# Decoder step: forget-gated attention, gated recurrence, gated mixing, per-layer embedding

A Trainium2 kernel in Tile, and a series of changes to it. Each change is traced through the code, then its result is given.

The kernel normalises 1024 prompt rows and 64 sample rows, transposes them on the tensor engine, and splits activations and weights into high and low `F32R` parts so that three matmuls form most products. An opening phase computes the value and forget-gate projections for row blocks 0 and 1 while the eight `C_V` weight panels are still being loaded and split. Later phases run attention per head pair, a convolution with a gated recurrence per 128-channel panel, gated mixing of the two branches, and output projections with a final embedding product. Weight panels pass through the two-slot tags of `wpool`, and PSUM tiles through pools such as `mm`, `p1t` and `p1v`. Tile derives the semaphores and slot waits, while `tc.manual_schedule` keeps the tensor engine in code order, and the scalar and vector engines as well during the opening.

## The inputs

The reference program's inputs, by name, type and shape:

~~~text
x_prompt: float32 [1, 1024, 1024]
x_sample: float32 [1, 64, 1024]
p_prompt: float32 [1, 1, 1024, 256]
p_sample: float32 [1, 1, 64, 256]
cache_k: float32 [1, 1, 128, 16, 64]
cache_v: float32 [1, 1, 128, 16, 64]
cache_logf: float32 [1, 1, 128, 16]
state_h: float32 [1, 1, 1024]
state_conv: float32 [1, 1, 3, 1024]
w_in: float32 [1, 1024, 8208]
conv_w: float32 [1, 4, 1024]
conv_b: float32 [1, 1024]
w_rg_a: float32 [1, 16, 64, 64]
b_rg_a: float32 [1, 1024]
w_rg_x: float32 [1, 16, 64, 64]
b_rg_x: float32 [1, 1024]
a_param: float32 [1, 1024]
b_f: float32 [1, 16]
w_branch: float32 [1, 2, 1024, 1024]
w_o: float32 [1, 1024, 1024]
g_pre: float32 [1, 1024]
g_post: float32 [1, 1024]
w_ple_gate: float32 [1, 1024, 1024]
w_ple_proj: float32 [1, 256, 1024]
g_ple: float32 [1, 1024]
~~~

## The kernel

This version passes the check below. Parts that the changes do not touch are left out, as marked.

~~~python
from collections import deque
import concourse.bass as bass
import concourse.tile as tile
from concourse import mybir
F32 = mybir.dt.float32
F32R = mybir.dt.float32r
AF = mybir.ActivationFunctionType
ALU = mybir.AluOpType
AX = mybir.AxisListType
P = 128
D = 1024
KT = D // P
SEQ = 1024
DEC = 64
T = SEQ + DEC
NBLK = SEQ // P
PAST = 128
NH = 16
HD = 64
NP = NH // 2
PLE = 256
EPS = 1e-6
NEG = -1e30
C_XA, C_GA, C_Q, C_K, C_V, C_GB, C_FL, C_MA, C_MB = (
    0, 1024, 2048, 3072, 4096, 5120, 6144, 6160, 7184)
CH = [(0, 364), (364, 364), (728, 360)]
VCH = [(0, 346), (346, 346), (692, 348)]
W_SC = 1092
GC = 364
LAT_S0, LAT_S1, LAT_T, LAT_V = 2500.0, 3200.0, 2500.0, 1500.0
AHEAD = 4000
WAKE = 32
GA_EARLY = (1, 3, 5)
LN1P = [1.0 / 15, 1.0 / 13, 1.0 / 11, 1.0 / 9, 1.0 / 7, 1.0 / 5, 1.0 / 3]
class Pool:
    def __init__(self, tc, **kw):
        self.guard = tc.tile_pool(**kw)
        self.pool = self.guard.__enter__()
    def tile(self, *a, **kw):
        return self.pool.tile(*a, **kw)
    def close(self):
        self.guard.__exit__(None, None, None)
def hybrid_step(tc, a, o):
    nc = tc.nc
    PSUM = bass.MemoryType.PSUM
    act, dve, pool, pe, sp = nc.scalar, nc.vector, nc.gpsimd, nc.tensor, nc.sync
    def sb(name, bufs=1, side=None):
        kw = {"side": side} if side else {}
        return Pool(tc, name=name, bufs=bufs, reuse_waits="tile", **kw)
    def ps(name, bufs=1):
        return Pool(tc, name=name, bufs=bufs, space=PSUM, reuse_waits="tile")
    def f(ap):
        return ap.bitcast(F32)
    def copy_act(out, in_, scale=1.0):
        act.activation(out=out, in_=in_, func=AF.Copy, scale=scale)
    def sub(eng, out, in0, in1):
        eng.tensor_tensor(out=out, in0=in0, in1=in1, op=ALU.subtract)
    dram = Pool(tc, name="dram", bufs=1, space=bass.MemoryType.DRAM)
    d_rows = dram.tile([NH, 6, SEQ], F32, name="d_rows")
    d_cs = dram.tile([2, NH, PAST + DEC], F32, name="d_cs")
    d_ma = dram.tile([KT, P, T], F32, name="d_ma")
    d_mb = dram.tile([KT, P, T], F32, name="d_mb")
    d_y = dram.tile([NP, P, T], F32, name="d_y")
    d_gb = dram.tile([KT, P, T], F32, name="d_gb")
    d_ga = dram.tile([KT, P, T], F32, name="d_ga")
    d_mix = dram.tile([KT, P, T], F32, name="d_mix")
    cst = sb("cst")
    warm = cst.tile([P, 1], F32, name="warm")
    dve.memset(warm[:, :], 1.0)
    act.activation(out=warm[:, :], in_=warm[:, :], func=AF.Sqrt)
    ident = cst.tile([P, P], F32, name="ident")
    pool.memset(ident[:, :], 1.0)
    pool.affine_select(out=ident[:, :], in_=ident[:, :], compare_op=ALU.is_equal, fill=0.0,
                       base=0, pattern=[[-1, P]], channel_multiplier=1)
    mask = cst.tile([P, P], F32, name="mask")
# ... lines 76 to 78 left out
    mask_s = cst.tile([P, PAST + DEC], F32, name="mask_s")
# ... lines 80 to 84 left out
    head_of = cst.tile([2, P], F32, name="head_of")
# ... lines 86 to 90 left out
    ones = cst.tile([P, PAST + DEC], F32, name="ones")
    pool.memset(ones[:, :], 1.0)
    vt = cst.tile([P, 96], F32, name="vt")
    sp4 = cst.tile([P, KT], F32, name="sp4")
    nsp8 = cst.tile([P, KT], F32, name="nsp8")
    fin = cst.tile([P, 8, KT], F32, name="fin")
    small = sb("small", bufs=2)
    def tiny(n, name, w=1, tag=None):
        return small.tile([P, w], F32, name=name, tag=tag or name)[:n, :]
    def rstd_of(ss, out, scale, tmp=None):
        n = ss.shape[0]
        v, y, t = tmp or [tiny(n, f"r_{c}") for c in "vyt"]
        dve.tensor_scalar(out=v, in0=ss, scalar1=scale, scalar2=EPS, op0=ALU.mult, op1=ALU.add)
        act.activation(out=y, in_=v, func=AF.Sqrt)
        dve.reciprocal(out=y, in_=y)
        dve.tensor_tensor(out=t, in0=y, in1=y, op=ALU.mult)
        dve.tensor_tensor(out=t, in0=t, in1=v, op=ALU.mult)
        dve.tensor_scalar(out=t, in0=t, scalar1=-0.5, scalar2=1.5, op0=ALU.mult, op1=ALU.add)
        dve.tensor_tensor(out=out, in0=y, in1=t, op=ALU.mult)
    def half_log1p_exp_neg_abs(pl, x, w, name):
        e, s, q = (pl.tile([P, w], F32, name=f"{name}_{k}")[:, :] for k in "esq")
        dve.scalar_tensor_tensor(out=e, in0=x, scalar=-1.0, in1=x, op0=ALU.mult, op1=ALU.max)
        act.activation(out=e, in_=e, func=AF.Exp, scale=-1.0)
        dve.tensor_scalar(out=s, in0=e, scalar1=2.0, scalar2=None, op0=ALU.add)
        dve.reciprocal(out=s, in_=s)
# ... lines 116 to 122 left out
    def three(out, ah, al, bh, bl, start, stop):
        pe.matmul(out, ah, bh, start=start, stop=False)
        pe.matmul(out, ah, bl, start=False, stop=False)
        pe.matmul(out, al, bh, start=False, stop=stop)
    def passes(out, pairs):
        for i, ((ah, al), (bh, bl)) in enumerate(pairs):
            three(out, ah, al, bh, bl, i == 0, i == len(pairs) - 1)
    def passes_half(out, pairs):
        n = len(pairs)
        for i, (xhl, (bh, bl)) in enumerate(pairs):
            if i == 0:
                pe.matmul(out, xhl, bh, start=True, stop=False)
            pe.matmul(out[:DEC, :], xhl[:, :DEC], bl, start=False, stop=False)
            if i > 0:
                pe.matmul(out, xhl, bh, start=False, stop=(i == n - 1))
    def panel_steps(pl, wh, wl, xs, evac, chunks=CH):
        for c, (t0, n) in enumerate(chunks):
            acc = pl.tile([P, 512], F32, name="acc", tag="acc")
            for k in range(KT):
                three(acc[:, :n], wh[:, k, :], wl[:, k, :], xs[k][0][:, t0:t0 + n], xs[k][1][:, t0:t0 + n],
                      k == 0, k == KT - 1)
                if k == KT - 1:
                    evac(c, t0, n, acc[:, :n])
                yield
    def run(steps):
        for _ in steps:
            pass
    w_in = a["w_in"]
    w_br = a["w_branch"]
    order = tc.manual_schedule(engines={pe.engine})
    order.__enter__()
    wpool = sb("wpool", bufs=2)
    gates = deque([(w_in[:, c + k * P:c + (k + 1) * P], d[k]) for c, d in ((C_MA, d_ma), (C_MB, d_mb), (C_GB, d_gb))
                   for k in range(KT)])
    gates.extend((w_in[:, C_GA + k * P:C_GA + (k + 1) * P], d_ga[k]) for k in GA_EARLY)
    n_gates = len(gates)
    qk_left = deque(range(NP))
    branch_a = [("x", 0)]
    for k in range(KT):
        branch_a += [("x", k + 1)] if k + 1 < KT else []
        branch_a += [("g", k)] if k not in GA_EARLY else []
    later = deque([(w_in[:, (C_XA if t == "x" else C_GA) + k * P:][:, :P], (t, k)) for t, k in branch_a]
                  + [(w_br[i * D:(i + 1) * D, k * P:(k + 1) * P], (t, k)) for i, t in enumerate("ab") for k in range(KT)])
    may_project = [lambda p: p == 0]
    ahead = deque()
    def choose():
        if qk_left and may_project[0](qk_left[0]) and len(gates) <= n_gates - 2:
            p = qk_left.popleft()
            ks, qs_ = (w_in[:, c + p * P:c + (p + 1) * P] for c in (C_K, C_Q))
            return [(ks, ("k", p)), (qs_, ("q", p))]
        if gates:
            src, dst = gates.popleft()
            return [(src, ("r", dst))]
        if not qk_left and later:
            return [later.popleft()]
        return []
    def fetch(src, tag):
        raw = wpool.tile([P, KT, P], F32, name="wraw")
        tc.keep_in_program_order(sp.dma_start(raw[:, :, :], src.rearrange("(k p) n -> p k n", p=P)))
        ahead.append([tag, raw, None])
    chosen = deque()
    def look_ahead():
        while len(ahead) < 2:
            if not chosen:
                chosen.extend(choose())
            if not chosen:
                return
            fetch(*chosen.popleft())
    def split_next(eng):
        if ahead and ahead[0][2] is None:
            raw = ahead[0][1]
            wh = wpool.tile([P, KT, P], F32R, name="wh")
            wl = wpool.tile([P, KT, P], F32R, name="wl")
            copy_act(wh[:, :, :], raw[:, :, :])
            sub(eng, wl[:, :, :], raw[:, :, :], f(wh[:, :, :]))
            ahead[0][2] = (wh, wl)
    def panel(eng=None):
        look_ahead()
        if not ahead:
            return None
        split_next(eng or dve)
        tag, _, w = ahead.popleft()
        look_ahead()
        split_next(eng or dve)
        return tag, w
    def spill(dst, t0, n, z):
        s = wpool.tile([P, GC], F32, name="st")
        copy_act(s[:, :n], z)
        act.dma_start(dst[:, t0:t0 + n], s[:, :n])
    mm = ps("mm", bufs=2)
    xpool = sb("xpool")
    XH = [xpool.tile([P, 4, T], F32R, name=f"xh{g}") for g in range(2)]
    XL = [xpool.tile([P, 4, T], F32R, name=f"xl{g}") for g in range(2)]
    xs = [(XH[k // 4][:, k % 4, :], XL[k // 4][:, k % 4, :]) for k in range(KT)]
    p1t = ps("p1t", bufs=2)
    p1v = ps("p1v", bufs=4)
    p1 = sb("p1")
    flp = sb("flp", side="right")
    fl = flp.tile([P, NBLK + 1, NH], F32, name="fl")
    lp = flp.tile([P, NH], F32, name="lp")
    g_pre = p1.tile([P, D], F32, name="g_pre")
    bf = p1.tile([P, NH], F32, name="bf")
    x_src = [(a["x_prompt"][b * P:(b + 1) * P, :], P, b * P) for b in range(NBLK)]
    x_src.append((a["x_sample"], DEC, SEQ))
    wvh = p1.tile([P, KT, 1040], F32R, name="wvh")
    wvl = p1.tile([P, KT, 1040], F32R, name="wvl")
    wf_raw = p1.tile([P, KT, NH], F32, name="wf_raw")
    xsl = p1.tile([P, KT, P], F32R, name="xsl")
    x_in = []
    x_nm = {}
    def load_x(b):
        src, n, _ = x_src[b]
        t = p1.tile([P, D], F32, name="x_in", tag="x_in", bufs=2)
        sp.dma_start(t[:n, :], src)
        x_in.append(t)
    raws = {}
    def load_wv(k):
        if k in (3, 4):
            raw = wpool.tile([P, KT, P], F32, name="wraw").rearrange("p k n -> p (k n)")
        else:
            raw = p1.tile([P, D], F32, name="wv_raw", tag="wv_raw", bufs=3)
        sp.dma_start(raw[:, :], w_in[k * P:(k + 1) * P, C_V:C_V + D])
        raws[k] = raw
    def split_wv(k):
        raw = raws.pop(k)
        copy_act(wvh[:, k, :D], raw[:, :])
        c = VCH[-1][0] if k else 0
        if k:
            sub(dve, wvl[:, k, :c], raw[:, :c], f(wvh[:, k, :c]))
        sub(pool, wvl[:, k, c:D], raw[:, c:], f(wvh[:, k, c:D]))
    def square_x(b):
        _, n, t0 = x_src[b]
        x = x_in[b]
        xn = p1.tile([P, D], F32, name="xn", tag="xn", bufs=1)
        ss = tiny(n, "ss")
        act.activation(out=xn[:n, :], in_=x[:n, :], func=AF.Square, accum_out=ss)
        x_nm[b] = xn, ss
    def rstd_x(b):
        r = tiny(x_src[b][1], "r_r")
        rstd_of(x_nm[b][1], r, 1.0 / D)
        x_nm[b] = x_nm[b][0], r
    def scale_x(b):
        _, n, _ = x_src[b]
        x = x_in[b]
        xn, r = x_nm[b]
        for c in (slice(0, D // 2), slice(D // 2, D)):
            dve.scalar_tensor_tensor(out=xn[:n, c], in0=x[:n, c], scalar=r, in1=g_pre[:n, c],
                                     op0=ALU.mult, op1=ALU.mult)
        x_nm[b] = xn
    def norm_x(b):
        square_x(b)
        rstd_x(b)
        scale_x(b)
    def turn_x(b):
        _, n, t0 = x_src[b]
        xn = x_nm.pop(b)
        for g in range(2):
            tp = p1t.tile([P, 4, P], F32, name="tp", tag="tp")
            for j in range(4):
                k = 4 * g + j
                pe.transpose(tp[:, j, :n], xn[:n, k * P:(k + 1) * P], ident[:n, :n])
            h, l = XH[g][:, :, t0:t0 + n], XL[g][:, :, t0:t0 + n]
            copy_act(h, tp[:, :, :n])
            sub(dve, l, tp[:, :, :n], f(h))
            if n == DEC:
                pool.tensor_copy(xsl[:, 4 * g:4 * g + 4, :DEC], f(h))
                pool.tensor_copy(xsl[:, 4 * g:4 * g + 4, DEC:], f(l))
    load_x(0)
    load_wv(0)
    sp.dma_start(g_pre[:, :], a["g_pre"].partition_broadcast(P))
    sp.dma_start(wf_raw[:, :, :], w_in[:, C_FL:C_FL + NH].rearrange("(k p) n -> p k n", p=P))
    load_wv(1)
    load_x(1)
    for k in range(2, KT):
        load_wv(k)
    act.dma_start(bf[:, :], a["b_f"].partition_broadcast(P))
    wake = p1t.tile([P, 512], F32, name="wake", tag="tp")
    for _ in range(WAKE):
        pe.transpose(wake[:, :P], ident[:, :], ident[:, :])
    opening = tc.manual_schedule(engines={act.engine, dve.engine})
    opening.__enter__()
    square_x(0)
    rstd_x(0)
    split_wv(0)
    scale_x(0)
    turn_x(0)
    copy_act(wvh[:, :, D:], wf_raw[:, :, :])
    sub(pool, wvl[:, :, D:], wf_raw[:, :, :], f(wvh[:, :, D:]))
    split_wv(1)
    square_x(1)
    rstd_x(1)
    split_wv(2)
    scale_x(1)
    split_wv(3)
    split_wv(4)
    load_x(2)
    load_x(3)
    sp.dma_start(lp[:, :], a["cache_logf"])
    vec = p1.tile([96, P], F32, name="vec")
    at = 0
    for name in ("conv_w", "conv_b", "b_rg_a", "b_rg_x", "a_param", "state_h", "state_conv"):
        n = a[name].shape[0]
        sp.dma_start(vec[at:at + n, :], a[name])
        at += n
    V_CW, V_CB, V_BA, V_BX, V_AP, V_H0, V_HIST = 0, 32, 40, 48, 56, 64, 72
    pool.memset(fl[:, NBLK, :], 0.0)
    def weights(k, c):
        c0, w = VCH[c]
        return wvh[:, k, c0:c0 + w], wvl[:, k, c0:c0 + w]
    def evac_v(b, c, acc):
        _, n, t0 = x_src[b]
        v_out = o["v_prompt"][t0:t0 + n, :] if b < NBLK else o["v_sample"]
        c0, w = VCH[c]
        wv = min(w, D - c0)
        v_sb = p1.tile([P, VCH[-1][1]], F32, name="v_sb", tag="v_sb", bufs=2)
        copy_act(v_sb[:n, :wv], acc[:n, :wv])
        if b == NBLK:
            lo = p1.tile([DEC, VCH[-1][1]], F32, name="v_lo", tag="v_lo", bufs=1)
            copy_act(lo[:, :w], acc[DEC:, :w])
            dve.tensor_tensor(out=v_sb[:n, :wv], in0=acc[:n, :wv], in1=lo[:, :wv], op=ALU.add)
        act.dma_start(v_out[:, c0:c0 + wv], v_sb[:n, :wv])
        if wv < w:
            dve.tensor_tensor(out=fl[:n, b, :], in0=acc[:n, wv:w], in1=bf[:n, :], op=ALU.add)
            if b == NBLK:
                dve.tensor_tensor(out=fl[:n, b, :], in0=fl[:n, b, :], in1=lo[:, wv:w], op=ALU.add)
    pair = [[p1v.tile([P, 512], F32, name="vacc", tag="vacc") for _ in VCH]]
    pair.append([p1v.tile([P, 512], F32, name="vacc", tag="vacc"),
                 mm.tile([P, 512], F32, name="acc", tag="acc"), mm.tile([P, 512], F32, name="acc", tag="acc")])
    def rows(b, ks):
        for k in ks:
            xh, xl = (t[:, b * P:(b + 1) * P] for t in xs[k])
            for p in range(3):
                for c, (_, w) in enumerate(VCH):
                    wh, wl = weights(k, c)
                    pe.matmul(pair[b][c][:, :w], xl if p == 2 else xh, wl if p == 1 else wh,
                              start=(k == 0 and p == 0), stop=(k == KT - 1 and p == 2))
    rows(0, range(4))
    turn_x(1)
    for k in (5, 6, 7):
        split_wv(k)
    opening.__exit__(None, None, None)
    rows(0, [4])
    rows(1, range(5))
    norm_x(2)
    rows(0, (5, 6, 7))
    for c in range(3):
        evac_v(0, c, pair[0][c])
    rows(1, [5])
    turn_x(2)
    rows(1, (6, 7))
    for c in range(3):
        evac_v(1, c, pair[1][c])
    for b in range(2, NBLK + 1):
        _, n, t0 = x_src[b]
        if b + 1 <= NBLK:
            norm_x(b + 1)
            if b + 2 <= NBLK:
                load_x(b + 2)
        for c, (_, w) in enumerate(VCH):
            acc = p1v.tile([P, 512], F32, name="vacc", tag="vacc")
            if b < NBLK:
                passes(acc[:, :w], [((xs[k][0][:, t0:t0 + P], xs[k][1][:, t0:t0 + P]), weights(k, c))
                                    for k in range(KT)])
            else:
# ... lines 387 to 390 left out
        if b == 2:
            vt_p = p1t.tile([P, 4, P], F32, name="vt_p", tag="tp")
            pe.transpose(vt_p[:, 0, :96], vec[:, :], ident[:96, :96])
            dve.tensor_copy(vt[:, :], vt_p[:, 0, :96])
        if b == NBLK - 2:
            look_ahead()
            split_next(dve)
    p1.close()
    p1b = sb("p1b")
    tri = p1b.tile([P, P], F32, name="tri")
# ... lines 401 to 406 left out
    lf = p1b.tile([P, NBLK + 1, NH], F32, name="lf")
# ... lines 408 to 412 left out
    def gate_panel():
        (_, dst), w = panel()
        run(panel_steps(mm, *w, xs, lambda c, t0, n, z: spill(dst, t0, n, z)))
    gate_panel()
    nb = NBLK * NH
    cum_p = p1t.tile([P, 512], F32, name="cum_p", tag="tp")
    pe.matmul(cum_p[:, :nb], tri[:, :], lf2[:, :nb], start=True, stop=True)
    tot_p = p1v.tile([P, 512], F32, name="tot_p", tag="vacc")
    pe.matmul(tot_p[:, :nb], ones[:, :P], lf2[:, :nb], start=True, stop=True)
    cs_p = p1v.tile([P, 512], F32, name="cs_p", tag="vacc")
    pe.matmul(cs_p[:, :NH], tri[:, :], lp[:, :], start=True, stop=True)
    cs_p2 = p1v.tile([P, 512], F32, name="cs_p2", tag="vacc")
    pe.matmul(cs_p2[:DEC, :NH], ones[:, :DEC], lp[:, :], start=True, stop=False)
    pe.matmul(cs_p2[:DEC, :NH], tri[:DEC, :DEC], lf[:DEC, NBLK, :], start=False, stop=True)
    off = p1b.tile([P, NBLK, NH], F32, name="off")
    dve.memset(off[:, 0, :], 0.0)
    for b in range(1, NBLK):
        dve.tensor_tensor(out=off[:, b, :], in0=tot_p[:, (b - 1) * NH:b * NH], in1=off[:, b - 1, :], op=ALU.add)
    cum = p1b.tile([P, NBLK, NH], F32, name="cum")
    cum2 = cum.rearrange("p b h -> p (b h)")
    dve.tensor_tensor(out=cum2, in0=cum_p[:, :nb], in1=off.rearrange("p b h -> p (b h)"), op=ALU.add)
    cs = p1b.tile([P, 2, NH], F32, name="cs")
# ... lines 435 to 437 left out
    for half in range(2):
        ct = p1t.tile([P, 512], F32, name="ct", tag="tp")
        for j in range(4):
            pe.transpose(ct[:NH, j * P:(j + 1) * P], cum[:, half * 4 + j, :], ident[:, :])
        cr = p1b.tile([NH, 6, 512], F32R, name="cr", tag="cr", bufs=2)
        copy_act(cr[:, 4, :], ct[:NH, :])
        sub(dve, cr[:, 5, :], ct[:NH, :], f(cr[:, 4, :]))
        dve.tensor_scalar(out=cr[:, 0:2, :], in0=f(cr[:, 4:6, :]), scalar1=-1.0, scalar2=None, op0=ALU.mult)
        for j in (2, 3):
            for q in range(4):
                pool.tensor_copy(cr[:, j, q * P:(q + 1) * P], ones[:NH, :P])
        sp.dma_start(d_rows[:, :, half * 512:(half + 1) * 512], f(cr[:, :, :]))
    cs_t = p1v.tile([P, 512], F32, name="cs_t", tag="vacc")
    pe.transpose(cs_t[:NH, :PAST], cs[:, 0, :], ident[:, :])
    pe.transpose(cs_t[:NH, PAST:PAST + DEC], cs[:DEC, 1, :], ident[:DEC, :DEC])
    cs_r = p1b.tile([NH, 2, PAST + DEC], F32, name="cs_r")
# ... lines 454 to 458 left out
    neg = p1b.tile([P, KT], F32, name="neg")
# ... lines 460 to 471 left out
    qs = p2.tile([P, P], F32, name="qs")
    pool.memset(qs[:, :], 0.0)
    diag = [tuple(p2.tile([P, 512], F32R, name=f"diag{i}{s}") for s in "hl") for i in range(2)]
# ... lines 475 to 481 left out
    def spent(ns):
        now[0] += ns
    def project_k(p):
        for j in range(2):
            h = 2 * p + j
            t = {n: p2.tile([P, SEQ], F32R, name=n, tag=n, bufs=3) for n in ("q1", "q2", "k1", "k2")}
# ... lines 488 to 490 left out
        k_t[p] = p2.tile([P, T], F32, name="k_t", tag="k_t", bufs=1)
        def evac(c, t0, n, z):
            m = min(n, SEQ - t0)
            copy_act(k_t[p][:, t0:t0 + n], z)
            for j in range(2):
                t, zj = heads[2 * p + j], z[j * HD:(j + 1) * HD, :m]
                copy_act(t["k1"][:HD, t0:t0 + m], zj)
                sub(dve, t["k2"][:HD, t0:t0 + m], zj, f(t["k1"][:HD, t0:t0 + m]))
            if c == len(CH) - 1:
                for j in range(2):
                    t = heads[2 * p + j]
                    sp.dma_start(f(t["k1"][HD:, :]), f(t["k1"][:HD, :]))
        return evac
    def project_q(p):
        def evac(c, t0, n, z):
            m = min(n, SEQ - t0)
            for j in range(2):
# ... lines 508 to 541 left out
    def load_v(p):
        raw = p2.tile([P, NBLK, P], F32, name="v_raw", tag="v_raw", bufs=1)
        sp.dma_start(raw[:, :, :], o["v_prompt"][:, p * P:(p + 1) * P].rearrange("(b q) d -> q b d", q=P))
        for j in range(2):
            vv = p2.tile([P, NBLK, 2, HD], F32R, name="vv", tag="vv", bufs=3)
            src = raw[:, :, j * HD:(j + 1) * HD]
            pool.tensor_copy(vv[:, :, 0, :], src)
            sub(pool, vv[:, :, 1, :], src, f(vv[:, :, 0, :]))
            heads_v[2 * p + j] = vv
    heads_v = {}
    smp = {}
    def load_sample(p):
        cols = slice(p * P, (p + 1) * P)
        L = PAST + DEC
        t = {n: p2.tile(s, F32, name=n, tag=n, bufs=1) for n, s in
             (("kc", [P, P]), ("vc", [P, P]), ("vn", [DEC, P]), ("ckr", [2, L]), ("cqr", [1, P]))}
        sp.dma_start(t["kc"][:, :], a["cache_k"][:, cols])
        sp.dma_start(t["vc"][:, :], a["cache_v"][:, cols])
        sp.dma_start(t["vn"][:, :], o["v_sample"][:, cols])
        sp.dma_start(t["ckr"][:, :], d_cs[1, 2 * p:2 * p + 2, :])
        sp.dma_start(t["cqr"].rearrange("o (h t) -> o h t", h=2), d_cs[0:1, 2 * p:2 * p + 2, PAST:])
        smp[p] = t
    def scores(h, q2, par, pr):
# ... lines 565 to 569 left out
        s = p2s.tile([P, 1024 if big else 512], F32, name="s2" if big else "s1", tag="s2" if big else "s1")
# ... lines 571 to 596 left out
    def turn(u, g, q2, pr):
        tp = p2t.tile([P, 512], F32, name="tp2", tag="tp2")
# ... lines 599 to 604 left out
        else:
            th = p2.tile([P, 512], F32R, name="th", tag="th", bufs=2)
            tl = p2.tile([P, 512], F32R, name="tl", tag="tl", bufs=2)
# ... lines 608 to 616 left out
    def values(u, g, h, q2):
        vv = heads_v[h]
        if g == 0:
            pvs[u] = p2v.tile([P, 512], F32, name="pv", tag="pv")
# ... lines 621 to 629 left out
        if g == q2:
            lo = p2.tile([HD, 256], F32, name="lo", tag="lo", bufs=1)
            y = p2.tile([HD, 256], F32, name="y", tag="y", bufs=2)
# ... lines 633 to 636 left out
    def keys_out(p, g):
        bs = range(4 * g, min(4 * g + 4, NBLK + 1))
        tp = p2t.tile([P, 512], F32, name="tpk", tag="tp2")
        st = p2.tile([P, 512], F32, name="k_st", tag="k_st", bufs=1)
# ... lines 641 to 652 left out
    LS = PAST + DEC
    def sample_keys(p):
        t = smp[p]
        t["ks"] = p2.tile([P, LS], F32, name="ks", tag="ks", bufs=1)
        tp = p2t.tile([P, 512], F32, name="tps", tag="tp2")
        pe.transpose(tp[:, :P], t["kc"][:, :], ident[:, :])
        spent(109.0)
        copy_act(t["ks"][:, :PAST], tp[:, :P])
        pool.tensor_copy(t["ks"][:, PAST:], k_t[p][:, SEQ:])
    def sample_scores(p):
        t = smp[p]
        s = p2s.tile([P, 512], F32, name="s1", tag="s1")
# ... lines 665 to 672 left out
        pr = t["pr"] = p2.tile([P, LS], F32, name="prs", tag="prs", bufs=1)
# ... lines 674 to 676 left out
    def sample_turn(p):
        t = smp[p]
        pr = t["pr"]
        tp = p2t.tile([P, 512], F32, name="tps2", tag="tp2")
        pe.transpose(tp[:, :P], pr[:, :PAST], ident[:, :])
        pe.transpose(tp[:DEC, P:2 * P], pr[:, PAST:], ident[:, :])
        spent(218.0)
        pt = t["pt"] = p2.tile([P, 2, P], F32, name="pts", tag="pts", bufs=1)
        copy_act(pt[:, 0, :], tp[:, :P])
        copy_act(pt[:DEC, 1, :], tp[:DEC, P:2 * P])
    def sample_values(p):
        t = smp.pop(p)
        pv = p2v.tile([P, 512], F32, name="pvs", tag="pv")
        pe.matmul(pv[:, :P], t["vc"][:, :], t["pt"][:, 0, :], start=True, stop=False)
        pe.matmul(pv[:, :P], t["vn"][:, :], t["pt"][:DEC, 1, :], start=False, stop=True)
        spent(440.0)
        ys = p2.tile([P, DEC], F32, name="ys", tag="ys", bufs=1)
        for j in range(2):
            js = slice(j * HD, (j + 1) * HD)
            dve.tensor_copy(ys[js, :], pv[js, js])
        sp.dma_start(d_y[p][:, SEQ:], ys[:, :])
    units = [(h, q2) for h in range(NH) for q2 in (0, 3, 1, 2)]
    U = len(units)
    UP = 8
# ... lines 701 to 723 left out
    def ready(step):
# ... lines 725 to 738 left out
        if kind == "st":
            return max(due[("ss", x, 0)], t_free[0]) if ("ss", x, 0) in done else None
        if kind == "v":
            if ("t", x, i) not in done:
# ... lines 743 to 745 left out
    def go(step):
        kind, x, i = step
        if kind == "s":
            h, q2 = units[x]
            big = q2 >= 2
            if i == 0:
                prs[x] = [p2.tile([P, 1024 if big else 512], F32, name="pb" if big else "pm",
# ... lines 753 to 756 left out
            due[step] = now[0] + LAT_S1 + 3.0 * n
        elif kind == "ss":
            sample_scores(x)
            s_free["s1"] = now[0] + LAT_S0 + 400.0
# ... lines 761 to 787 left out
    def buffers_free(p):
        return p == 0 or all(x in done for x in (("s", UP * (p - 1) + 3, 1), ("ss", p - 1, 0), ("ko", p - 1, 2)))
    may_project[0] = lambda p: p == 0 or ("s", UP * (p - 1), 0) in done
    load_v(0)
    load_sample(0)
    fill = filler()
    while s_q or t_q or v_q:
        best = None
        for q in (s_q, v_q, t_q):
            if q:
                at = ready(q[0])
                if at is not None and at <= now[0]:
                    best = q
                    break
        if best is not None:
            go(best.popleft())
        elif not next(fill, False):
            at, best = min((r, i) for i, r in ((i, ready(q[0])) for i, q in enumerate((s_q, v_q, t_q)) if q)
                           if r is not None)
            now[0] = max(now[0], at)
    run(fill)
    p2v.close()
    p2t.close()
    p2s.close()
    p2.close()
    mm.close()
    mm = ps("mm8", bufs=8)
    ypool = sb("ypool", side="right")
    ya = [(ypool.tile([P, T], F32R, name=f"yah{k}"), ypool.tile([P, T], F32R, name=f"yal{k}")) for k in range(KT)]
    p3 = sb("p3")
    xps, us, gws = {}, {}, {}
    def cv(v, k):
        return vt[:, v + k:v + k + 1]
    def recur_in(k):
        raw = wpool.tile([P, GC], F32, name="st")[:, :2 * P].rearrange("p (i n) -> p i n", i=2)
        gh = p3.tile([P, 2, P], F32R, name="g_h")
        gl = p3.tile([P, 2, P], F32R, name="g_l")
        pool.memset(raw[:, :, :], 0.0)
        for i, name in enumerate(("w_rg_a", "w_rg_x")):
            for j in range(2):
                js = slice(j * HD, (j + 1) * HD)
                sp.dma_start(raw[js, i, js], a[name][2 * k + j])
        xp = p3.tile([P, W_SC + 3], F32, name="xp")
        pool.memset(xp[:, 0:3], 0.0)
        pool.memset(xp[:, W_SC + 2:W_SC + 3], 0.0)
        hist = vt[:, V_HIST:V_HIST + 24].rearrange("p (j k) -> p j k", k=KT)
        pool.tensor_copy(xp[:, SEQ + 3:SEQ + 6], hist[:, :, k])
        def evac(c, t0, n, z):
            m = min(n, SEQ - t0)
            copy_act(xp[:, t0 + 3:t0 + 3 + m], z[:, :m])
            if m < n:
                copy_act(xp[:, SEQ + 6:SEQ + 6 + DEC], z[:, m:n])
        tag, w = panel()
        assert tag == ("x", k)
        run(panel_steps(mm, *w, xs, evac))
        xps[k] = xp, raw, gh, gl
    def convolve(k):
        xp, raw, gh, gl = xps.pop(k)
        copy_act(gh[:, :, :], raw[:, :, :])
        sub(pool, gl[:, :, :], raw[:, :, :], f(gh[:, :, :]))
        pool.tensor_copy(fin[:, 0:3, k], xp[:, SEQ:SEQ + 3])
        pool.tensor_copy(fin[:, 3:6, k], xp[:, W_SC - 1:W_SC + 2])
        u = p3.tile([P, W_SC], F32, name="u")
        dve.tensor_scalar(out=u[:, :], in0=xp[:, 0:W_SC], scalar1=cv(V_CW, k), scalar2=cv(V_CB, k),
                          op0=ALU.mult, op1=ALU.add)
        for tap in range(1, 4):
            dve.scalar_tensor_tensor(out=u[:, :], in0=xp[:, tap:tap + W_SC], scalar=cv(V_CW + tap * KT, k),
                                     in1=u[:, :], op0=ALU.mult, op1=ALU.add)
        uh = p3.tile([P, W_SC], F32R, name="uh")
        ul = p3.tile([P, W_SC], F32R, name="ul", tag="ul")
        copy_act(uh[:, :], u[:, :])
        sub(dve, ul[:, :], u[:, :], f(uh[:, :]))
        us[k], gws[k] = (u, uh, ul), (gh, gl)
    def recur(k):
        col = slice(k, k + 1)
        (u, uh, ul), (gh, gl) = us.pop(k), gws.pop(k)
        r = p3.tile([P, W_SC], F32, name="r")
        x = p3.tile([P, W_SC], F32, name="x")
        for i, dst, bias in ((1, x, V_BX), (0, r, V_BA)):
            for c in range(3):
                cs_ = slice(c * GC, (c + 1) * GC)
                acc = mm.tile([P, 512], F32, name="gacc", tag="acc")
                three(acc[:, :GC], gh[:, i, :], gl[:, i, :], uh[:, cs_], ul[:, cs_], True, True)
                act.activation(out=dst[:, cs_], in_=acc[:, :GC], func=AF.Sigmoid, bias=cv(bias, k))
        e = p3.tile([P, W_SC], F32, name="e")
        act.activation(out=e[:, :], in_=r[:, :], func=AF.Exp, scale=nsp8[:, col])
        act.activation(out=r[:, :], in_=r[:, :], func=AF.Tanh, scale=sp4[:, col])
        pool.tensor_tensor(out=x[:, :], in0=x[:, :], in1=u[:, :], op=ALU.mult)
        q = p3.tile([P, W_SC], F32, name="q")
        act.activation(out=q[:, :], in_=r[:, :], func=AF.Sqrt)
        dve.scalar_tensor_tensor(out=r[:, :], in0=e[:, :], scalar=1.0, in1=r[:, :], op0=ALU.add, op1=ALU.mult)
        dve.tensor_scalar(out=r[:, :], in0=r[:, :], scalar1=-1.0, scalar2=1.0, op0=ALU.mult, op1=ALU.add)
# ... lines 880 to 888 left out
    def own_gate(k):
        sg = silus[k] = p3.tile([P, T], F32, name="sg")
        def evac(c, t0, n, z):
            c_ = slice(t0, t0 + n)
            act.activation(out=sg[:, c_], in_=z, func=AF.Sigmoid)
            dve.tensor_tensor(out=sg[:, c_], in0=z, in1=sg[:, c_], op=ALU.mult)
        if k in GA_EARLY:
            sp.dma_start(sg[:, :], d_ga[k])
            for t0, n in CH:
                s = wpool.tile([P, GC], F32, name="st")
                act.activation(out=s[:, :n], in_=sg[:, t0:t0 + n], func=AF.Sigmoid)
                dve.tensor_tensor(out=sg[:, t0:t0 + n], in0=s[:, :n], in1=sg[:, t0:t0 + n], op=ALU.mult)
            return
        tag, w = panel()
        assert tag == ("g", k)
        run(panel_steps(mm, *w, xs, evac))
    def recur_out(k):
        e, sg = states.pop(k), silus.pop(k)
        dve.tensor_tensor(out=sg[:, :SEQ], in0=e[:, :SEQ], in1=sg[:, :SEQ], op=ALU.mult)
        dve.tensor_tensor(out=sg[:, SEQ:], in0=e[:, SEQ + 3:SEQ + 3 + DEC], in1=sg[:, SEQ:], op=ALU.mult)
        copy_act(ya[k][0][:, :], sg[:, :])
        sub(dve, ya[k][1][:, :], sg[:, :], f(ya[k][0][:, :]))
    class Held:
        def __init__(self, want, xs):
            got, self.w = panel()
            assert got == want
            self.xs = xs
            self.accs = [mm.tile([P, 512], F32, name="held", tag="acc") for _ in CH]
        def part(self, ks, evac=None):
            for c, (t0, n) in enumerate(CH):
                for k in ks:
                    three(self.accs[c][:, :n], self.w[0][:, k, :], self.w[1][:, k, :],
                          self.xs[k][0][:, t0:t0 + n], self.xs[k][1][:, t0:t0 + n], k == 0, k == KT - 1)
                if evac:
                    evac(c, t0, n, self.accs[c][:, :n])
    recur_in(0)
    convolve(0)
# ... lines 926 to 945 left out
    yb = [tuple(ybpool.tile([P, T], F32R, name=f"yb{i}{k}") for i in "hl") for k in range(KT)]
    p4 = sb("p4", bufs=2)
    def branch_b(k):
        t = p4.tile([P, T], F32, name="yb_in")
        z = p4.tile([P, T], F32, name="gb_in")
        s = p4.tile([P, T], F32, name="gb_s", bufs=1)
        sp.dma_start(t[:, :], d_y[k])
        sp.dma_start(z[:, :], d_gb[k])
        act.activation(out=s[:, :], in_=z[:, :], func=AF.Sigmoid)
        pool.tensor_tensor(out=t[:, :], in0=t[:, :], in1=z[:, :], op=ALU.mult)
        dve.tensor_tensor(out=t[:, :], in0=t[:, :], in1=s[:, :], op=ALU.mult)
        h, l = yb[k]
        copy_act(h[:, :], t[:, :])
        sub(dve, l[:, :], t[:, :], f(h[:, :]))
    def gate_in(pl, src):
        g = pl.tile([P, T], F32, name="gate", tag="gate", bufs=2)
        sp.dma_start(g[:, :], src)
        act.activation(out=g[:, :], in_=g[:, :], func=AF.Sigmoid)
        return g
    g_next = gate_in(p4, d_ma[0])
    for of in range(KT):
# ... lines 967 to 969 left out
        def evac_a(c, t0, n, z):
            s = wpool.tile([P, GC], F32, name="st")
            dve.tensor_tensor(out=s[:, :n], in0=z, in1=g[:, t0:t0 + n], op=ALU.mult)
            sp.dma_start(d_mix[of][:, t0:t0 + n], s[:, :n])
# ... lines 974 to 980 left out
        if of == 2:
            ft_p = mm.tile([P, 512], F32, name="ft_p", tag="acc")
            pe.transpose(ft_p[:64, :P], fin.rearrange("p s k -> p (s k)"), ident[:, :])
            ft = p4.tile([64, P], F32, name="ft", bufs=1)
# ... lines 985 to 991 left out
    NQ = 4
    QW = D // NQ
# ... lines 994 to 996 left out
    mix = [tuple(mxpool.tile([P, T], F32R, name=f"mx{i}{of}") for i in "hl") for of in range(KT)]
    def mix_in(of):
        g = gate_in(p5, d_mb[of])
        m = p5.tile([P, T], F32, name="ma_in", tag="ma_in", bufs=2)
        sp.dma_start(m[:, :], d_mix[of])
        return g, m
    def quarter(pl, raws, src, q):
        wh = pl.tile([P, KT, QW], F32R, name="wqh", tag="wqh")
        wl = pl.tile([P, KT, QW], F32R, name="wql", tag="wql")
        for i in range(2):
            ks_ = slice(4 * i, 4 * i + 4)
            raw = raws.tile([P, KT, P], F32, name="wraw", tag="wraw", bufs=2).rearrange("p (k a) n -> p k (a n)", a=2)
            sp.dma_start(raw, src[4 * i * P:(4 * i + 4) * P, q * QW:(q + 1) * QW].rearrange("(k p) n -> p k n", p=P))
            copy_act(wh[:, ks_, :], raw)
            sub(dve, wl[:, ks_, :], raw, f(wh[:, ks_, :]))
        return wh, wl
    m_next = mix_in(0)
    wo = []
    for of in range(KT):
# ... lines 1016 to 1018 left out
        def evac_b(c, t0, n, z):
            s = wpool.tile([P, GC], F32, name="st")
            c_ = slice(t0, t0 + n)
            dve.tensor_tensor(out=s[:, :n], in0=z, in1=g[:, c_], op=ALU.mult)
            dve.tensor_tensor(out=s[:, :n], in0=s[:, :n], in1=ma_[:, c_], op=ALU.add)
            copy_act(mix[of][0][:, c_], s[:, :n])
            sub(dve, mix[of][1][:, c_], s[:, :n], f(mix[of][0][:, c_]))
# ... lines 1026 to 1038 left out
    hs = [hpool.tile([P, D], F32, name=f"h{b}") for b in range(NBLK + 1)]
    ssq = hpool.tile([P, NBLK + 1, NQ], F32, name="ssq")
    pool.memset(ssq[DEC:, NBLK, :], 1.0)
    rs6 = hpool.tile([P, 4, NBLK + 1], F32, name="rs6")
    g_post = hpool.tile([P, D], F32, name="g_post")
    sp.dma_start(g_post[:, :], a["g_post"].partition_broadcast(P))
    wo.append(quarter(wq, p6, a["w_o"], 1))
    mxs = p6.tile([P, KT, P], F32R, name="mxs")
# ... lines 1047 to 1051 left out
    def load_pin(b):
        _, n, t0 = x_src[b]
        pin = pins[b] = tpool.tile([P, PLE], F32, name="pe_in", tag="pe_in", bufs=2)
        sp.dma_start(pin[:n, :], a["p_prompt"][t0:t0 + n, :] if b < NBLK else a["p_sample"])
    def turn_h(b, pl, psum):
        n = x_src[b][1]
        pin = pins.pop(b)
        th = pl.tile([P, 10, P], F32R, name="hth", tag="hth")
        tl = pl.tile([P, 10, P], F32R, name="htl", tag="htl")
        for g in range(3):
            ks_ = range(4 * g, min(4 * g + 4, 10))
            tp = psum.tile([P, 4, P], F32, name="tp7", tag="acc")
# ... lines 1064 to 1073 left out
    def rstd_post(b0, b1):
        v, y, t, r = (rs6[:, i, b0:b1] for i in range(4))
        dve.tensor_reduce(out=r, in_=ssq[:, b0:b1, :], axis=AX.X, op=ALU.add)
        rstd_of(r, r, 1.0 / D, (v, y, t))
    x_res = {}
    def load_res(b, pl):
        src, n, _ = x_src[b]
        x = x_res[b] = pl.tile([P, D], F32, name="x6", tag="x6")
        sp.dma_start(x[:n, :], src)
    def post_norm(b):
        n = x_src[b][1]
        hb, x = hs[b][:n, :], x_res.pop(b)
        dve.scalar_tensor_tensor(out=hb, in0=hb, scalar=rs6[:n, 3, b:b + 1], in1=g_post[:n, :],
                                 op0=ALU.mult, op1=ALU.mult)
        dve.tensor_tensor(out=hb, in0=hb, in1=x[:n, :], op=ALU.add)
# ... lines 1089 to 1092 left out
    for q in range(NQ):
# ... lines 1094 to 1102 left out
        for b in range(NBLK + 1):
            _, n, t0 = x_src[b]
            acc = mm.tile([P, 512], F32, name="acc6", tag="acc")
# ... lines 1106 to 1110 left out
            else:
                passes_half(acc[:, :QW], [(mxs[:, k, :], pairs[k]) for k in range(KT)])
                lo = p6.tile([DEC, QW], F32, name="lo6")
                copy_act(lo[:, :], acc[DEC:, :QW])
                dve.tensor_tensor(out=hs[b][:n, qc], in0=acc[:n, :QW], in1=lo[:, :], op=ALU.add)
            jk = p6.tile([P, QW], F32, name="junk", tag="junk", bufs=1)
# ... lines 1117 to 1131 left out
    pr_raw = p7.tile([P, 2, D], F32, name="pr_raw", bufs=1)
    wph = p7.tile([P, 2, D], F32R, name="wph", bufs=1)
    wpl = p7.tile([P, 2, D], F32R, name="wpl", bufs=1)
# ... lines 1135 to 1138 left out
    g_ple = p7.tile([P, D], F32, name="g_ple", bufs=1)
    sp.dma_start(g_ple[:, :], a["g_ple"].partition_broadcast(P))
    load_res(B7[3], p7)
    def product(b, acc, k0, pairs):
        th, tl = ops[b]
        _, n, _ = x_src[b]
        if n == P:
            passes(acc, [((th[:, k0 + k, :], tl[:, k0 + k, :]), w) for k, w in enumerate(pairs)])
            return acc
        passes_half(acc, [(th[:, k0 + k, :], w) for k, w in enumerate(pairs)])
        lo = p7.tile([DEC, QW], F32, name="lo7")
        copy_act(lo[:, :], acc[DEC:, :])
        dve.tensor_tensor(out=lo[:, :], in0=acc[:n, :], in1=lo[:, :], op=ALU.add)
        return lo
    def gate_q(b, ple, q):
        n = x_src[b][1]
        acc = mm.tile([P, 512], F32, name="acc7", tag="acc")
        z = product(b, acc[:, :QW], 0, [(wg[q][0][:, k, :], wg[q][1][:, k, :]) for k in range(KT)])
        act.activation(out=ple[:n, q * QW:(q + 1) * QW], in_=z[:n, :], func=AF.Sigmoid)
    def proj_q(b, ple, q):
        n = x_src[b][1]
        qc = slice(q * QW, (q + 1) * QW)
        acc = mm.tile([P, 512], F32, name="acc7p", tag="acc")
        z = product(b, acc[:, :QW], KT, [(wph[:, k, qc], wpl[:, k, qc]) for k in range(2)])
        return lambda: dve.tensor_tensor(out=ple[:n, qc], in0=z[:n, :], in1=ple[:n, qc], op=ALU.mult)
    def y_out(b):
        _, n, t0 = x_src[b]
        return o["y_prompt"][t0:t0 + n, :] if b < NBLK else o["y_sample"]
    def finish(b, ple):
        n = x_src[b][1]
        pb = ple[:n, :]
        for q in range(NQ):
            proj_q(b, ple, q)()
        jk = p7.tile([P, D], F32, name="junk7", bufs=1)
        ss, r = tiny(n, "ss"), tiny(n, "r_r")
        act.activation(out=jk[:n, :], in_=pb, func=AF.Square, accum_out=ss)
        rstd_of(ss, r, 1.0 / D)
        dve.scalar_tensor_tensor(out=pb, in0=pb, scalar=r, in1=g_ple[:n, :], op0=ALU.mult, op1=ALU.mult)
        dve.tensor_tensor(out=pb, in0=pb, in1=hs[b][:n, :], op=ALU.add)
        sp.dma_start(y_out(b), pb)
    ples = [None] * len(B7)
    for i7, b in enumerate(B7[:-1]):
        ples[i7] = p7.tile([P, D], F32, name="ple")
# ... lines 1182 to 1195 left out
    ple = p7.tile([P, D], F32, name="ple")
    pg = p7.tile([P, D], F32, name="junk7", bufs=1)
    ss4 = p7.tile([P, NQ], F32, name="ss4")
    times = [proj_q(b, ple, q) for q in range(NQ)]
    for q in range(NQ):
# ... lines 1201 to 1204 left out
        sq = p7.tile([P, QW], F32, name="lo7s", bufs=1)
# ... lines 1206 to 1225 left out
_VIEWS = {
# ... lines 1227 to 1233 left out
_OUTS = [
# ... lines 1235 to 1242 left out
def kernel(**inputs):
# ... lines 1244 to 1248 left out
    for name, shape in _VIEWS.items():
        x = _np.ascontiguousarray(inputs[name]).reshape(shape)
        arrays[f"in_{name}"] = x
        ins[name] = nc.dram_tensor(f"in_{name}", shape, mybir.dt.from_np(x.dtype), kind="ExternalInput").ap()
    for name, shape, _ in _OUTS:
        outs[name] = nc.dram_tensor(f"out_{name}", shape, F32, kind="ExternalOutput").ap()
# ... lines 1255 to 1259 left out
~~~

## The check

Each version is built for the chip and then run in the instruction-level simulator with its race detector on. The run must end, and the outputs must be finite and agree with the reference within bounds. A version can fail by a data race (a PSUM bank conflict among them), a semaphore race, a deadlock, NaN or inf, wrong values, a read of memory that it has not written, or a refusal by the build. The simulator fills memory that was never written with NaN and refuses most reads of bytes that still belong to an earlier tile. Tile gives a tile its slot at its first write; tiles of one tag take their slots in the order in which the code first writes them, while other ready work may be reordered; a deadlock over slots is found when the kernel is built.

## Change 1, to the kernel above

~~~diff
--- before.py
+++ after.py
@@ -246,33 +246,19 @@
     def split_wv(k):
         raw = raws.pop(k)
         copy_act(wvh[:, k, :D], raw[:, :])
-        c = VCH[-1][0] if k else 0
-        if k:
-            sub(dve, wvl[:, k, :c], raw[:, :c], f(wvh[:, k, :c]))
-        sub(pool, wvl[:, k, c:D], raw[:, c:], f(wvh[:, k, c:D]))
-    def square_x(b):
+        sub(pool if k % 2 == 0 else dve, wvl[:, k, :D], raw[:, :], f(wvh[:, k, :D]))
+    def norm_x(b):
         _, n, t0 = x_src[b]
         x = x_in[b]
         xn = p1.tile([P, D], F32, name="xn", tag="xn", bufs=1)
         ss = tiny(n, "ss")
         act.activation(out=xn[:n, :], in_=x[:n, :], func=AF.Square, accum_out=ss)
-        x_nm[b] = xn, ss
-    def rstd_x(b):
-        r = tiny(x_src[b][1], "r_r")
-        rstd_of(x_nm[b][1], r, 1.0 / D)
-        x_nm[b] = x_nm[b][0], r
-    def scale_x(b):
-        _, n, _ = x_src[b]
-        x = x_in[b]
-        xn, r = x_nm[b]
+        r = tiny(n, "r_r")
+        rstd_of(ss, r, 1.0 / D)
         for c in (slice(0, D // 2), slice(D // 2, D)):
             dve.scalar_tensor_tensor(out=xn[:n, c], in0=x[:n, c], scalar=r, in1=g_pre[:n, c],
                                      op0=ALU.mult, op1=ALU.mult)
         x_nm[b] = xn
-    def norm_x(b):
-        square_x(b)
-        rstd_x(b)
-        scale_x(b)
     def turn_x(b):
         _, n, t0 = x_src[b]
         xn = x_nm.pop(b)
@@ -287,13 +273,13 @@
             if n == DEC:
                 pool.tensor_copy(xsl[:, 4 * g:4 * g + 4, :DEC], f(h))
                 pool.tensor_copy(xsl[:, 4 * g:4 * g + 4, DEC:], f(l))
+    g_row = p1.tile([1, D], F32, name="g_row")
+    act.dma_start(g_row[:, :], a["g_pre"][None, :])
     load_x(0)
+    act.dma_start(wf_raw[:, :, :], w_in[:, C_FL:C_FL + NH].rearrange("(k p) n -> p k n", p=P))
     load_wv(0)
-    sp.dma_start(g_pre[:, :], a["g_pre"].partition_broadcast(P))
-    sp.dma_start(wf_raw[:, :, :], w_in[:, C_FL:C_FL + NH].rearrange("(k p) n -> p k n", p=P))
-    load_wv(1)
     load_x(1)
-    for k in range(2, KT):
+    for k in range(1, KT):
         load_wv(k)
     act.dma_start(bf[:, :], a["b_f"].partition_broadcast(P))
     wake = p1t.tile([P, 512], F32, name="wake", tag="tp")
@@ -301,20 +287,19 @@
         pe.transpose(wake[:, :P], ident[:, :], ident[:, :])
     opening = tc.manual_schedule(engines={act.engine, dve.engine})
     opening.__enter__()
-    square_x(0)
-    rstd_x(0)
+    for c in range(2):
+        gp = mm.tile([P, 512], F32, name="acc", tag="acc")
+        pe.matmul(gp[:, :], ones[:1, :P], g_row[:, c * 512:(c + 1) * 512], start=True, stop=True)
+        copy_act(g_pre[:, c * 512:(c + 1) * 512], gp[:, :])
+    norm_x(0)
     split_wv(0)
-    scale_x(0)
     turn_x(0)
     copy_act(wvh[:, :, D:], wf_raw[:, :, :])
-    sub(pool, wvl[:, :, D:], wf_raw[:, :, :], f(wvh[:, :, D:]))
+    sub(dve, wvl[:, :, D:], wf_raw[:, :, :], f(wvh[:, :, D:]))
     split_wv(1)
-    square_x(1)
-    rstd_x(1)
+    norm_x(1)
     split_wv(2)
-    scale_x(1)
     split_wv(3)
-    split_wv(4)
     load_x(2)
     load_x(3)
     sp.dma_start(lp[:, :], a["cache_logf"])
@@ -356,20 +341,20 @@
                     wh, wl = weights(k, c)
                     pe.matmul(pair[b][c][:, :w], xl if p == 2 else xh, wl if p == 1 else wh,
                               start=(k == 0 and p == 0), stop=(k == KT - 1 and p == 2))
-    rows(0, range(4))
+    half = KT // 2
+    rows(0, range(half))
     turn_x(1)
-    for k in (5, 6, 7):
+    for k in range(half, KT):
         split_wv(k)
     opening.__exit__(None, None, None)
-    rows(0, [4])
-    rows(1, range(5))
+    rows(1, range(half))
     norm_x(2)
-    rows(0, (5, 6, 7))
+    rows(0, range(half, KT))
     for c in range(3):
         evac_v(0, c, pair[0][c])
-    rows(1, [5])
+    rows(1, range(half, KT - 1))
     turn_x(2)
-    rows(1, (6, 7))
+    rows(1, [KT - 1])
     for c in range(3):
         evac_v(1, c, pair[1][c])
     for b in range(2, NBLK + 1):
~~~

The change builds `g_pre` with `ones`-row matmuls of `g_row` through two `mm` tiles instead of a broadcast load, folds the `norm_x` pieces together, and reassigns and reorders the weight splits, loads and `rows` calls. Two things are to be checked: whether both `gp` tiles give back their `acc` slots before `pair[1]` first writes them, and whether every `wv_raw` and `xn` slot is released without a cyclic wait.

`mm` has two slots of tag `acc`, and a `gp` tile of 512 fp32 columns is one 2 KiB bank, so the loop over `c` occupies both. Each `gp` has one writer, its matmul, and one reader, the `copy_act` into half of `g_pre`. Both copies stand first in the opening's scalar-engine order. `pair[1]` takes its two `acc` slots at its first write, in `rows(1, range(half))`, which follows `rows(0, range(half))` and `turn_x(1)` on `pe`. That write waits for the two copies, and the copies need only `g_row` and `ones`.

Panels 0, 1, 2, 5, 6 and 7 share three `wv_raw` slots, so loads 5, 6 and 7 wait for `split_wv` of 0, 1 and 2. Those splits, and the `norm_x` calls before them, need loads 0 to 2, `load_x(0)` and `load_x(1)`, all ahead on `sp`, besides `g_row` and `wf_raw`, whose loads stand on `act`. The single `xn` passes to `norm_x(1)` after the eight transposes of `turn_x(0)`, which precede every `rows` call on `pe`. Splits 0 to 3 and then `range(half, KT)` write every panel that `rows` reads, so no wait closes a circle.

Verdict: it passes the check.

Result: the version passed the check.

## Change 2, to the kernel above

~~~diff
--- before.py
+++ after.py
@@ -322,7 +322,7 @@
     at = 0
     for name in ("conv_w", "conv_b", "b_rg_a", "b_rg_x", "a_param", "state_h", "state_conv"):
         n = a[name].shape[0]
-        sp.dma_start(vec[at:at + n, :], a[name])
+        pool.dma_start(vec[at:at + n, :], a[name])
         at += n
     V_CW, V_CB, V_BA, V_BX, V_AP, V_H0, V_HIST = 0, 32, 40, 48, 56, 64, 72
     pool.memset(fl[:, NBLK, :], 0.0)
~~~

The change issues the seven small loads that fill `vec` from the `pool` queue instead of the `sp` queue. Two things are to be checked: whether the transpose into `vt_p` waits until all seven loads have landed in the 96 rows of `vec`, and whether the `pool` queue can issue these loads among its `sub` and `memset` work without a cyclic wait.

The seven loads start at rows 0, 32, 40, 48, 56, 64 and 72 of `vec`, and the last brings 24 rows, which ends at 96. Their reader is `pe.transpose(vt_p[:, 0, :96], vec[:, :], ident[:96, :96])`, which takes all 96 rows, so Tile gives it a dependency on each of the seven writers. The Trainium skill's DMA page states that a DMA issued from GpSimd has all 16 engines post to its semaphore, each only after its data, so a full count means landed data. The transpose therefore waits for every row, whichever queue issued the load.

`vec` has its own tag in `p1` and is first written here, so the loads wait for no slot. Ahead of them in the code, `pool` has the `sub` calls of `split_wv(0)` to `split_wv(4)` and of `wf_raw`. These wait for `copy_act` results and raw loads issued by `sp`, and neither depends on `vec`. The `memset` of `fl[:, NBLK, :]` behind them writes another tile. The edges of `vec` run from the loads towards `vt_p` and the release of `vec`, and none runs back, so the queue drains.

Verdict: it passes the check.

Result: the version passed the check.

## Change 3, on top of change 1

~~~diff
--- before.py
+++ after.py
@@ -29,7 +29,7 @@
 GC = 364
 LAT_S0, LAT_S1, LAT_T, LAT_V = 2500.0, 3200.0, 2500.0, 1500.0
 AHEAD = 4000
-WAKE = 32
+WAKE = 20
 GA_EARLY = (1, 3, 5)
 LN1P = [1.0 / 15, 1.0 / 13, 1.0 / 11, 1.0 / 9, 1.0 / 7, 1.0 / 5, 1.0 / 3]
 class Pool:
~~~

The change lowers `WAKE` from 32 to 20, so that fewer transposes of `ident` are written into `wake` before the `gp` matmuls. Two things are to be checked: whether no later instruction reads `wake` or relies on how many transposes filled it, and whether the first `gp` matmul waits for `ones` and `g_row` by its own dependencies, however soon the tensor engine reaches it.

All the transposes of the loop write the same 128 columns, `wake[:, :P]`, from `ident`. Tag `tp` has two slots, and the next tile to take the slot of `wake` is one of `turn_x`, the `g = 1` tile of `turn_x(0)` if the slots rotate. That tile's four transposes fill 4 × 128 = 512 columns, the whole bank, before `copy_act(h, tp[:, :, :n])` reads it. So nothing left by `wake` reaches a result, and the slot is handed on after the twentieth write just as after the thirty-second.

The first `gp` matmul reads `ones[:1, :P]`, written by `pool.memset(ones[:, :], 1.0)`, and `g_row`, written by a DMA on the `act` queue. Each is a read after a write by another engine or a DMA, so Tile puts a wait for each in front of the matmul. The loop supplied neither wait. Its two `gp` banks belong to `mm`, apart from the `tp` slots. Reaching the matmul 12 transposes sooner lengthens a wait but changes no operand, and `norm_x(0)` still follows the copies into `g_pre`.

Verdict: it passes the check.

Result: the version passed the check.
